# Ordering of the in-place decay exponentials on the scalar engine in the pipelined RWKV-7 recurrence

A Trainium2 kernel in raw Bass, reviewed for correctness before it was run.

## The reference

~~~python
import math
import jax, jax.numpy as jnp
from jax import lax
import numpy as np
D_MODEL = 2048
BATCH = 1
SEQ = 512
DEPTH = 2
DEC_BATCH = 8
DEC_SEQ = 4
PAST_LEN = 4096
PAGE_SIZE = 128
N_MIXERS = 2
N_RWKV = (DEPTH + 1) // 2
N_HGRN = DEPTH // 2
RWKV_HEAD = 64
RWKV_HEADS = D_MODEL // RWKV_HEAD
RWKV_DECAY_LORA = max(32, int(round(1.8 * D_MODEL ** 0.5 / 32)) * 32)
RWKV_AAA_LORA = max(32, int(round(1.8 * D_MODEL ** 0.5 / 32)) * 32)
RWKV_MV_LORA = max(32, int(round(1.3 * D_MODEL ** 0.5 / 32)) * 32)
RWKV_GN_EPS = 1e-5 * RWKV_HEAD
N_SHIFT_MIX = 6
HGRN_EXPAND = 128
HGRN_HEADS = D_MODEL // HGRN_EXPAND
HGRN_DK = HGRN_EXPAND
HGRN_DV = D_MODEL // HGRN_HEADS
HGRN_CHUNK = 64
NORM_EPS = 1e-6
GATE_FLOOR = 1e-30
kernel_name = 'hybrid_rwkv7_hgrn2_decode_step'
def rms_norm(x, w):
    x32 = x.astype(jnp.float32)
    y = x32 * lax.rsqrt(jnp.mean(x32 * x32, axis=-1, keepdims=True) + NORM_EPS)
    return (y * w.astype(jnp.float32)).astype(x.dtype)
def rwkv7_mix(x, shift_prev, wkv_prev, v_first, vres, mu, w_in, w0, w1, w2, a0, a1, a2,
              k_k, k_a, r_k, ln_w, ln_b, w_o):
    B, T, D = x.shape
    f32 = jnp.float32
    x_prev = jnp.concatenate([shift_prev[:, None, :].astype(x.dtype), x[:, :-1]], axis=1)
    xs = x[:, :, None, :] + (x_prev - x)[:, :, None, :] * mu
    proj = jnp.einsum('btnd,nde->btne', xs[:, :, :4], w_in)
    r, k, v, z = proj[:, :, 0], proj[:, :, 1], proj[:, :, 2], proj[:, :, 3]
    xv, xw, xa = xs[:, :, 2], xs[:, :, 4], xs[:, :, 5]
    w_log = -jax.nn.softplus(-(w0 + jnp.tanh(xw @ w1) @ w2)) - 0.5
    decay = jnp.exp(-jnp.exp(w_log.astype(f32)))
    if vres is None:
        v_first = v
    else:
        v0, v1, v2 = vres
        v = v + (v_first - v) * jax.nn.sigmoid(v0 + (xv @ v1) @ v2)
    a = jax.nn.sigmoid(a0 + (xa @ a1) @ a2)
    heads = lambda t: t.reshape(B, T, RWKV_HEADS, RWKV_HEAD).astype(f32)
    kk = heads(k * k_k)
    kk = kk / jnp.maximum(jnp.sqrt(jnp.sum(kk * kk, axis=-1, keepdims=True)), 1e-12)
    k = k * (1.0 + (a - 1.0) * k_a)
    rh, kh, vh, ah, wh = heads(r), heads(k), heads(v), heads(a), heads(decay)
    bh = kk * ah
    def step(S, inp):
        r_t, w_t, k_t, v_t, kk_t, b_t = inp
        sa = jnp.einsum('bhvk,bhk->bhv', S, -kk_t)
        S = S * w_t[:, :, None, :] + sa[..., None] * b_t[:, :, None, :] + v_t[..., None] * k_t[:, :, None, :]
        return S, jnp.einsum('bhvk,bhk->bhv', S, r_t)
    tm = lambda t: jnp.moveaxis(t, 1, 0)
    S_fin, y = lax.scan(step, wkv_prev.astype(f32), (tm(rh), tm(wh), tm(kh), tm(vh), tm(kk), tm(bh)))
    y = jnp.moveaxis(y, 0, 1)
    mean = jnp.mean(y, axis=-1, keepdims=True)
    var = jnp.mean(jnp.square(y - mean), axis=-1, keepdims=True)
    y = ((y - mean) * lax.rsqrt(var + RWKV_GN_EPS)).reshape(B, T, D) * ln_w + ln_b
    bonus = jnp.sum(rh * kh * r_k, axis=-1, keepdims=True) * vh
    y = y + bonus.reshape(B, T, D)
    out = (y.astype(x.dtype) * jax.nn.silu(z)) @ w_o
    return out, x[:, -1], S_fin, v_first
def hgrn2_mix(x, S_prev, lb, w_in, norm_w, w_o):
    B, T, D = x.shape
    f32 = jnp.float32
    q, f_logit, i, z = jnp.split(x @ w_in, 4, axis=-1)
    f_logit = f_logit.astype(f32)
    f = lb + (1.0 - lb) * jax.nn.sigmoid(f_logit)
    log_f = jnp.log(jnp.maximum(f, GATE_FLOOR))
    k = (1.0 - lb) * jax.nn.sigmoid(-f_logit)
    q = jax.nn.silu(q.astype(f32)) * HGRN_DK ** -0.5
    c = math.gcd(T, HGRN_CHUNK)
    nc = T // c
    chunks = lambda t, d: t.reshape(B, nc, c, HGRN_HEADS, d).transpose(1, 0, 3, 2, 4)
    qc, kc = chunks(q, HGRN_DK), chunks(k, HGRN_DK)
    vc = chunks(i.astype(f32), HGRN_DV)
    gc = jnp.cumsum(chunks(log_f, HGRN_DK), axis=3)
    mask = jnp.tril(jnp.ones((c, c), dtype=bool))[:, :, None]
    def chunk_step(S, inp):
        q_c, k_c, v_c, G = inp
        diff = G[:, :, :, None, :] - G[:, :, None, :, :]
        dec = jnp.where(mask, jnp.exp(jnp.minimum(diff, 0.0)), 0.0)
        A = jnp.einsum('bhtd,bhsd,bhtsd->bhts', q_c, k_c, dec)
        o = jnp.einsum('bhts,bhse->bhte', A, v_c) + jnp.einsum('bhtd,bhde->bhte', q_c * jnp.exp(G), S)
        G_last = G[:, :, -1:, :]
        S = jnp.exp(G_last[:, :, 0, :, None]) * S + jnp.einsum('bhsd,bhse->bhde', k_c * jnp.exp(G_last - G), v_c)
        return S, o
    S_fin, o = lax.scan(chunk_step, S_prev.astype(f32), (qc, kc, vc, gc))
    o = o.transpose(1, 0, 3, 2, 4).reshape(B, T, HGRN_HEADS, HGRN_DV)
    o = o * lax.rsqrt(jnp.mean(o * o, axis=-1, keepdims=True) + NORM_EPS) * norm_w
    out = (o.reshape(B, T, D).astype(x.dtype) * jax.nn.silu(z)) @ w_o
    return out, S_fin
def setup_inputs(seed: int = 0) -> dict:
    key = jax.random.key(seed)
    ks = jax.random.split(key, 32)
    f32 = jnp.float32
    D = D_MODEL
    nrm = lambda kk, shape, s: s * jax.random.normal(kk, shape, f32)
    return {
        'x_prompt': nrm(ks[0], (BATCH, SEQ, D), 1.0),
        'x_sample': nrm(ks[1], (DEC_BATCH, DEC_SEQ, D), 1.0),
        'state_rwkv_shift': nrm(ks[2], (N_RWKV, DEC_BATCH, D), 1.0),
        'state_rwkv_wkv': nrm(ks[3], (N_RWKV, DEC_BATCH, RWKV_HEADS, RWKV_HEAD, RWKV_HEAD), 0.5),
        'state_hgrn': nrm(ks[4], (N_HGRN, DEC_BATCH, HGRN_HEADS, HGRN_DK, HGRN_DV), 0.5),
        'norm_pre': 1.0 + nrm(ks[5], (DEPTH, D), 0.02),
        'norm_post': 1.0 + nrm(ks[6], (DEPTH, D), 0.02),
        'rwkv_mu': jax.random.uniform(ks[7], (N_RWKV, N_SHIFT_MIX, D), f32),
        'rwkv_w_in': nrm(ks[8], (N_RWKV, 4, D, D), D ** -0.5),
        'rwkv_w0': jax.random.uniform(ks[9], (N_RWKV, D), f32, -4.0, 1.0),
        'rwkv_w1': nrm(ks[10], (N_RWKV, D, RWKV_DECAY_LORA), D ** -0.5),
        'rwkv_w2': nrm(ks[11], (N_RWKV, RWKV_DECAY_LORA, D), 0.1 * RWKV_DECAY_LORA ** -0.5),
        'rwkv_a0': nrm(ks[12], (N_RWKV, D), 0.1),
        'rwkv_a1': nrm(ks[13], (N_RWKV, D, RWKV_AAA_LORA), D ** -0.5),
        'rwkv_a2': nrm(ks[14], (N_RWKV, RWKV_AAA_LORA, D), RWKV_AAA_LORA ** -0.5),
        'rwkv_v0': nrm(ks[15], (N_RWKV - 1, D), 0.1),
        'rwkv_v1': nrm(ks[16], (N_RWKV - 1, D, RWKV_MV_LORA), D ** -0.5),
        'rwkv_v2': nrm(ks[17], (N_RWKV - 1, RWKV_MV_LORA, D), RWKV_MV_LORA ** -0.5),
        'rwkv_k_k': 0.85 + nrm(ks[18], (N_RWKV, D), 0.05),
        'rwkv_k_a': 1.0 + nrm(ks[19], (N_RWKV, D), 0.05),
        'rwkv_r_k': nrm(ks[20], (N_RWKV, RWKV_HEADS, RWKV_HEAD), 0.1),
        'rwkv_ln_w': 1.0 + nrm(ks[21], (N_RWKV, D), 0.02),
        'rwkv_ln_b': nrm(ks[22], (N_RWKV, D), 0.01),
        'rwkv_w_o': nrm(ks[23], (N_RWKV, D, D), D ** -0.5),
        'hgrn_w_in': nrm(ks[24], (N_HGRN, D, 4 * D), D ** -0.5),
        'hgrn_lb_logits': nrm(ks[25], (N_HGRN, HGRN_HEADS * HGRN_DK), 0.5),
        'hgrn_norm_w': 1.0 + nrm(ks[26], (N_HGRN, HGRN_DV), 0.02),
        'hgrn_w_o': nrm(ks[27], (N_HGRN, D, D), D ** -0.5),
    }
def reference(x_prompt, x_sample, state_rwkv_shift, state_rwkv_wkv, state_hgrn,
              norm_pre, norm_post, rwkv_mu, rwkv_w_in, rwkv_w0, rwkv_w1, rwkv_w2,
              rwkv_a0, rwkv_a1, rwkv_a2, rwkv_v0, rwkv_v1, rwkv_v2, rwkv_k_k, rwkv_k_a,
              rwkv_r_k, rwkv_ln_w, rwkv_ln_b, rwkv_w_o, hgrn_w_in, hgrn_lb_logits,
              hgrn_norm_w, hgrn_w_o):
    lb_soft = jax.nn.softmax(hgrn_lb_logits.astype(jnp.float32), axis=0)
    lower_bounds = jnp.cumsum(lb_soft, axis=0) - lb_soft[0]
    def trunk(x, shift0, wkv0, hgrn0):
        shifts, wkvs, hgrns = [], [], []
        v_first = None
        for layer in range(DEPTH):
            j = layer // N_MIXERS
            h = rms_norm(x, norm_pre[layer])
            if layer % N_MIXERS == 0:
                vres = None if j == 0 else (rwkv_v0[j - 1], rwkv_v1[j - 1], rwkv_v2[j - 1])
                out, sh, st, v_first = rwkv7_mix(
                    h, shift0[j], wkv0[j], v_first, vres, rwkv_mu[j], rwkv_w_in[j],
                    rwkv_w0[j], rwkv_w1[j], rwkv_w2[j], rwkv_a0[j], rwkv_a1[j], rwkv_a2[j],
                    rwkv_k_k[j], rwkv_k_a[j], rwkv_r_k[j], rwkv_ln_w[j], rwkv_ln_b[j], rwkv_w_o[j])
                shifts.append(sh.astype(x.dtype))
                wkvs.append(st.astype(x.dtype))
            else:
                out, st = hgrn2_mix(h, hgrn0[j], lower_bounds[j], hgrn_w_in[j], hgrn_norm_w[j], hgrn_w_o[j])
                hgrns.append(st.astype(x.dtype))
            x = x + rms_norm(out, norm_post[layer])
        return x, jnp.stack(shifts), jnp.stack(wkvs), jnp.stack(hgrns)
    B = x_prompt.shape[0]
    dt = x_prompt.dtype
    zero_shift = jnp.zeros((N_RWKV, B, D_MODEL), dt)
    zero_wkv = jnp.zeros((N_RWKV, B, RWKV_HEADS, RWKV_HEAD, RWKV_HEAD), dt)
    zero_hgrn = jnp.zeros((N_HGRN, B, HGRN_HEADS, HGRN_DK, HGRN_DV), dt)
    y_prompt, p_shift, p_wkv, p_hgrn = trunk(x_prompt, zero_shift, zero_wkv, zero_hgrn)
    y_sample, s_shift, s_wkv, s_hgrn = trunk(x_sample, state_rwkv_shift, state_rwkv_wkv, state_hgrn)
    return (y_prompt, y_sample, p_shift, p_wkv, p_hgrn, s_shift, s_wkv, s_hgrn)
_drawn_inputs = setup_inputs
def setup_inputs(seed=0):
    import zlib
    import numpy as np
    out = dict(_drawn_inputs(seed))
    spreads = {}
    factors = {'norm_post': 2.768,
     'rwkv_w1': 7.069,
     'rwkv_w2': 7.203,
     'rwkv_ln_w': 3.422,
     'rwkv_ln_b': 6.774,
     'hgrn_norm_w': 5.279}
    for name, (base, spread) in spreads.items():
        noise = np.random.default_rng([zlib.crc32(name.encode()), seed]).standard_normal(out[name].shape)
        drawn = base * np.exp(spread * noise) if base else spread * noise
        out[name] = __import__('jax').numpy.asarray(drawn.astype(out[name].dtype))
    for name, factor in factors.items():
        out[name] = (out[name] * factor).astype(out[name].dtype)
    return out
~~~

## The kernel before

This version failed with a data race:

~~~text
RaceCondition: Single-core race (core 0)
WRITE(c_cs) without proper synchronization with prior op READ(c_cs) which is Activation instruction #284, but this WRITE is only synchronized with Activation instructions through #279.
Prior Instruction I-11821 : ACT Activation out=[dt.float32@c_We0_set:[[16, 128], [1, 8]]] in=[dt.float32@c_cs_set+63:[[544, 128], [64, 8]], 0, -0.6065306663513184, 0] func=ActivationFunctionType.Exp  update:S[c_We]++1
Current Instruction I-11824 : ACT Activation out=[dt.float32@c_cs_set:[[544, 128], [1, 544]]] in=[dt.float32@c_cs_set:[[544, 128], [1, 544]], 0, -0.6065306663513184, 0] func=ActivationFunctionType.Exp  update:S[c_W]++1
~~~

Parts that the change does not touch are left out, as marked.

~~~python
from collections import namedtuple
from contextlib import ExitStack
import numpy as np
import concourse.bass as bass
from concourse import mybir
ALU = mybir.AluOpType
ACT = mybir.ActivationFunctionType
F32 = mybir.dt.float32
F32R = mybir.dt.float32r
P = 128
D = 2048
KT = D // P
SEQ = 512
NB, DS = 8, 4
SMP = NB * DS
T = SEQ + SMP
TH = T // 2
LORA = 96
HD = 64
C = 64
NCH = SEQ // C
NORM_EPS = 1e-6
GN_EPS = 1e-5 * HD
GATE_FLOOR = 1e-30
LN_SPLIT = 2.0 ** -50
KK_SCALE = 2.0 ** 20
DECAY = float(np.exp(np.float32(-0.5)))
RWKV_LEVELS = (1, 2, 4, 8, 16, 32)
HGRN_LEVELS = (1, 2, 4, 8, 16, 32)
PAR = ["pre0", "pre1", "post0", "post1", "mu0", "mu1", "mu2", "mu3", "mu4", "mu5", "w0", "a0",
       "k_k", "k_a", "r_k", "ln_w", "ln_b", "lb", "norm_w"]
NPAR = len(PAR)
# ... lines 33 to 46 left out
class Region:
    def __init__(self, nc, ctx, tag):
        self.nc, self.ctx, self.tag = nc, ctx, tag
    def sb(self, name, shape, dt=F32):
        return self.ctx.enter_context(self.nc.sbuf_tensor(f"{self.tag}_{name}", shape, dt))
    def ps(self, name, shape):
        return self.ctx.enter_context(self.nc.psum_tensor(f"{self.tag}_{name}", shape, F32))
    def sems(self, names):
        got = {n: self.ctx.enter_context(self.nc.semaphore(f"{self.tag}_{n}")) for n in names.split()}
# ... lines 56 to 72 left out
def rwkv_dense(nc, keep, lora, d):
    with ExitStack() as ctx:
        R = Region(nc, ctx, "ab")
# ... lines 76 to 99 left out
        NPRJ = 4
        PAIRS = KT // 2
        ALL = NPRJ * PAIRS
# ... lines 103 to 252 left out
def out_dense(nc, keep, d, tag, w_out, x_src, post, pre_next):
    with ExitStack() as ctx:
        R = Region(nc, ctx, tag)
# ... lines 256 to 274 left out
        PAIRS = KT // 2
# ... lines 276 to 399 left out
def rwkv_recurrence(nc, keep, lora, d):
    with ExitStack() as ctx:
        R = Region(nc, ctx, "c")
# ... lines 403 to 409 left out
        NL = len(RWKV_LEVELS)
# ... lines 411 to 413 left out
        S0 = sb("S0", [P, NB, HD])
        csx, sga, cs, Wi, ksq, rn, k2, rk, bb, rho, kkn = (
            sb(n, [P, T]) for n in ("csx", "sga", "cs", "Wi", "ksq", "rn", "k2", "rk", "bb", "rho", "kkn"))
        Wp, W, at, bt, kt = csx, cs, kkn, bb, k2
        bv = [sb(f"bv{b}", [P, T]) for b in range(2)]
        We = [sb(f"We{b}", [P, NCH + NB]) for b in range(2)]
        ybuf, yc, ysq, rs = (sb(n, [P, T]) for n in ("ybuf", "yc", "ysq", "rs"))
        MT, Mak, Mrb, Mrk, TiT, Ti, X = (sb(n, [P, SEQ]) for n in ("MT", "Mak", "Mrb", "Mrk", "TiT", "Ti", "X"))
# ... lines 422 to 431 left out
        s = R.sems("const_in r_in k_in v_in z_in w2_in S0_in zeroed "
                   "ss_mm ksq ssm lnk rn lora_w lora_a sgw sga scan csx Wi We Wp W kf k2 rk bonus_mm bv kkn bb rho "
                   "at bt kt at_b bds kds "
                   "r0_mm r0 ta_mm ta u0_mm u0 g_mm g wh_mm rhoe_mm rhoe chain_mm state y_mm y_ev eyed "
# ... lines 436 to 492 left out
            for sem in (s.yz_out, s.wp_out, s.ws_out):
                sp.wait_ge(sem, 16 * KT)
        @block.tensor
        def _(pe):
            def over_halves(lhsT, rhs):
                for a in range(2):
                    mm = pe.matmul(q[:, a, 0:TH], lhsT, rhs[:, a * TH:(a + 1) * TH], start=True, stop=True)
                return mm
            def stacked(out, lhsT, rhs, start=True, stop=True):
                for hh in range(2):
                    mm = pe.matmul(out[rows(hh)], lhsT[rows(hh)], rhs[rows(hh)], start=start, stop=stop,
                                   skip_group_check=not (start and stop))
                return mm
            def chunks(out, lhsT, rhs, c0=0):
                for c in range(c0, NCH):
                    mm = stacked(cut(out, c), cut(lhsT, c), cut(rhs, c))
                return mm
            def by_token(out, src):
                for c in range(NCH):
                    mm = stacked(cut(out, c), cut(src, c), k.eye)
                return mm
            def level_x(j, l):
                pe.wait_ge(s.ti, (NL - 1) * j + l)
                chunks(b1, MT, Ti).then_inc(s.x_mm, 1)
            def level_yt(j, l):
                pe.wait_ge(s.X, (NL - 1) * j + l)
                chunks(b0, X, TiT).then_inc(s.yt_mm, 1)
            def iterate(j, n):
                pe.wait_ge(s.sR if n == 0 else s.sU, j + 1 if n == 0 else 3 * j + n)
                stacked(cut(m_ps, 0), cut(Ms, 0), Rs if n == 0 else Us[(n - 1) % 2]).then_inc(s.sMU_mm, 1)
            pe.wait_ge(s.const_in, 16 * len(names))
            for i in range(-1, KT):
                j = i + 1
                back, front = i >= 0, j < KT
                if front:
                    pe.wait_ge(s.ksq, j + 1)
                    if i >= 1:
                        pe.wait_ge(s.lnv, i)
                    over_halves(k.bones[:, :], ksq).then_inc(s.ss_mm, 1)
                if back:
                    pe.wait_ge(s.mak, i + 1)
                    pe.wait_ge(s.vtok, i + 1)
                    chunks(b0, Mak, Vtok).then_inc(s.r0_mm, 1)
                if front:
                    pe.wait_ge(s.w2_in, 32 * (j + 1))
                    pe.wait_ge(s.ssm, j + 1)
                    over_halves(w2[:, 0, :], lora[0]).then_inc(s.lora_w, 1)
                if back:
                    pe.wait_ge(s.tit, (NL - 1) * (i + 1))
                    pe.wait_ge(s.atok, i + 1)
                    chunks(b1, TiT, Atok, 1).then_inc(s.ta_mm, 1)
                if front:
                    pe.wait_ge(s.sgw, j + 1)
                    over_halves(w2[:, 1, :], lora[1]).then_inc(s.lora_a, 1)
                if back:
                    pe.wait_ge(s.r0, i + 1)
                    chunks(b0, TiT, R0).then_inc(s.u0_mm, 1)
                    pe.wait_ge(s.ta, i + 1)
                    pe.wait_ge(s.btok, i + 1)
                    chunks(b1, TA, Btok, 1).then_inc(s.g_mm, 1)
                    pe.wait_ge(s.u0, i + 1)
                    pe.wait_ge(s.ktok, i + 1)
                    for c in range(NCH):
                        stacked(cut(b0, c), cut(Ktok, c), cut(Vtok, c), True, False)
                        mm = stacked(cut(b0, c), cut(Btok, c), cut(U0, c), False, True)
                    mm.then_inc(s.wh_mm, 1)
                    pe.wait_ge(s.g, i + 1)
                    pe.wait_ge(s.mrb, i + 1)
                    chunks(b1, TA, Mrb, 1).then_inc(s.rhoe_mm, 1)
                    pe.wait_ge(s.mrk, i + 1)
                for c in range(NCH):
                    if back:
                        if c:
                            pe.wait_ge(s.state, NCH * i + c)
                            stacked(cut(b0, c), cut(G, c), cut(S, c - 1)).then_inc(s.chain_mm, 1)
                        if c == 1:
                            pe.wait_ge(s.rhoe, i + 1)
                        stacked(cut(y_ps, c), cut(Vtok, c), cut(Mrk, c), True, False)
                        mm = stacked(cut(y_ps, c), cut(U0, c), cut(Mrb, c), False, c == 0)
                        if c:
                            mm = stacked(cut(y_ps, c), cut(S, c - 1), cut(rhoE, c), False, True)
                        if c == NCH - 1:
                            mm.then_inc(s.y_mm, 1)
                    if c == 2 and front:
                        pe.wait_ge(s.sga, j + 1)
                        pe.wait_ge(s.rk, j + 1)
                        over_halves(k.bones[:, :], rk).then_inc(s.bonus_mm, 1)
                if front:
                    pe.wait_ge(s.at, j + 1)
                    pe.wait_ge(s.bt, j + 1)
                    if back:
                        pe.wait_ge(s.state, NCH * (i + 1))
                    chunks(b0, bt, at).then_inc(s.mab_mm, 1)
                if back:
                    pe.wait_ge(s.y_ev, i + 1)
                    pe.wait_ge(s.sy, i + 1)
                    if front:
                        pe.wait_ge(s.bv, j + 1)
                    over_halves(k.center[:, :], ybuf).then_inc(s.mean_mm, 1)
                if front:
                    pe.wait_ge(s.kt, j + 1)
                    chunks(y_ps, kt, at).then_inc(s.mak_mm, 1)
                    pe.wait_ge(s.MT, j + 1)
                    level_x(j, 1)
                    pe.wait_ge(s.kds, j + 1)
                    pe.wait_ge(s.v_in, 16 * (j + 1))
                    if back:
                        pe.wait_ge(s.snew, i + 1)
                    win = slice(W0, T)
                    for n, (lhsT, rhs) in enumerate(((bt, at), (kt, at), (bt, rho), (kt, rho))):
                        stacked(cut(m_ps, n), lhsT[:, win], rhs[:, win])
                    for n, src in enumerate((bds[:, :], kds[:, :], vt[:, win])):
                        mm = stacked(cut(m_ps, 4 + n), src, k.eye)
                    mm.then_inc(s.sm_mm, 1)
                    level_yt(j, 1)
                    pe.wait_ge(s.mak, j + 1)
                    by_token(y_ps, bt).then_inc(s.btok_mm, 1)
                    level_x(j, 2)
                if back:
                    pe.wait_ge(s.ysq, i + 1)
                    pe.wait_ge(s.yc, i + 1)
                    over_halves(k.bones[:, :], ysq).then_inc(s.var_mm, 1)
                if front:
                    pe.wait_ge(s.btok, j + 1)
                    pe.wait_ge(s.rho, j + 1)
                    chunks(y_ps, bt, rho).then_inc(s.mrb_mm, 1)
                    level_yt(j, 2)
                    pe.wait_ge(s.stoks, j + 1)
                    pe.wait_ge(s.at_b, j + 1)
                    pe.wait_ge(s.S0_in, 16 * (j + 1))
                    stacked(cut(m_ps, 0), cut(Ms, 1), cut(toks, 2), True, False)
                    for b in range(NB):
                        mm = stacked(cut(m_ps, 0), cut(at_b, b), S0[:, b, :], False, b == NB - 1)
                    mm.then_inc(s.sR_mm, 1)
                    level_x(j, 3)
                    pe.wait_ge(s.mrb, j + 1)
                    by_token(y_ps, kt).then_inc(s.ktok_mm, 1)
                    level_yt(j, 3)
                    iterate(j, 0)
                    level_x(j, 4)
                    pe.wait_ge(s.ktok, j + 1)
                    chunks(y_ps, kt, rho).then_inc(s.mrk_mm, 1)
                    level_yt(j, 4)
                    iterate(j, 1)
                    level_x(j, 5)
                    pe.wait_ge(s.mrk, j + 1)
                    by_token(y_ps, at).then_inc(s.atok_mm, 1)
                    iterate(j, 2)
                    level_yt(j, 5)
                    pe.wait_ge(s.atok, j + 1)
                    by_token(y_ps, vt).then_inc(s.vtok_mm, 1)
                    pe.wait_ge(s.sU, 3 * j + 3)
                    stacked(m_ps[:, 0:SMP], cut(toks, 2), Ms[:, 3 * C + SMP:4 * C], True, False)
                    for b in range(NB):
                        cols = slice(DS * b, DS * b + DS)
                        stacked(m_ps[:, cols], S0[:, b, :], rho[:, SEQ + DS * b:SEQ + DS * b + DS], False, False)
                    stacked(m_ps[:, 0:SMP], Us[0], Ms[:, 2 * C + SMP:3 * C], False, True).then_inc(s.sy_mm, 1)
                    pe.wait_ge(s.sy, j + 1)
                    pe.wait_ge(s.Vm, j + 1)
                    pe.wait_ge(s.Um, j + 1)
                    stacked(m_ps, cut(toks, 1), Vm[:, :, :].rearrange("p b v -> p (b v)"), True, False)
                    stacked(m_ps, cut(toks, 0), Um[:, :, :].rearrange("p b v -> p (b v)"), False, True
                            ).then_inc(s.sd_mm, 1)
        @block.scalar
        def _(act):
            act.wait_ge(s.const_in, 16 * len(names))
            for i in range(-1, KT):
                j = i + 1
                back, front = i >= 0, j < KT
                if front:
                    w0, a0, k_k = (par(params, n, j) for n in ("w0", "a0", "k_k"))
                    act.wait_ge(s.k_in, 16 * (j + 1))
                    act.activation(ksq[:, :], kt_[:, :], ACT.Square, scale=k_k).then_inc(s.ksq, 1)
                    act.wait_ge(s.ssm, j + 1)
                    act.activation(rn[:, :], rn[:, :], ACT.Ln, scale=KK_SCALE).then_inc(s.lnk, 1)
                if back:
                    act.wait_ge(s.r0_mm, i + 1)
                    act.copy(R0[:, :], b0[:, :]).then_inc(s.r0, 1)
                if front:
                    act.wait_ge(s.lora_w, j + 1)
                    act.activation(halves(csx[:, :]), q[:, :, 0:TH], ACT.Sigmoid, bias=w0).then_inc(s.sgw, 1)
                if back:
                    act.wait_ge(s.ta_mm, i + 1)
                    act.copy(TA[:, C:], b1[:, C:]).then_inc(s.ta, 1)
                if front:
                    act.wait_ge(s.lora_a, j + 1)
                    act.activation(halves(sga[:, :]), q[:, :, 0:TH], ACT.Sigmoid, bias=a0).then_inc(s.sga, 1)
                if back:
                    act.wait_ge(s.u0_mm, i + 1)
                    act.copy(U0[:, :], b0[:, :]).then_inc(s.u0, 1)
                if front:
                    act.copy(by_chunk(TiT), each(k.eye)).then_inc(s.eyed, 1)
                    act.wait_ge(s.lnk, j + 1)
                    act.activation(rn[:, :], rn[:, :], ACT.Exp, scale=-0.5, bias=eps[:, 2:3]).then_inc(s.rn, 1)
                    act.wait_ge(s.csx, j + 1)
                    act.activation(Wi[:, :], cs[:, :], ACT.Exp, scale=DECAY).then_inc(s.Wi, 1)
                    We_j = We[j % 2]
                    act.activation(We_j[:, 0:NCH], cs[:, C - 1:SEQ:C], ACT.Exp, scale=-DECAY).then_inc(s.We, 1)
                    act.activation(We_j[:, NCH:], cs[:, SEQ + DS - 1:T:DS], ACT.Exp, scale=-DECAY).then_inc(s.We, 1)
                    act.activation(Wp[:, :], csx[:, :], ACT.Exp, scale=-DECAY).then_inc(s.Wp, 1)
                    act.activation(W[:, :], cs[:, :], ACT.Exp, scale=-DECAY).then_inc(s.W, 1)
                if back:
                    act.wait_ge(s.y_mm, i + 1)
                    act.copy(ybuf[:, 0:SEQ], y_ps[:, :]).then_inc(s.y_ev, 1)
                    act.wait_ge(s.mean_mm, i + 1)
                    act.activation(halves(ysq[:, :]), q[:, :, 0:TH], ACT.Square).then_inc(s.ysq, 1)
                    if i:
                        act.wait_ge(s.yz_out, 16 * i)
                    act.copy(halves(yc[:, :]), q[:, :, 0:TH]).then_inc(s.yc, 1)
                if front:
                    act.wait_ge(s.sMs, j + 1)
                    act.copy(toks[:, :], m_ps[:, 4 * C:7 * C]).then_inc(s.stoks, 1)
                    act.wait_ge(s.btok_mm, j + 1)
                    act.copy(Btok[:, :], y_ps[:, :]).then_inc(s.btok, 1)
                if back:
                    act.wait_ge(s.var_mm, i + 1)
                    act.activation(halves(rs[:, :]), q[:, :, 0:TH], ACT.Ln, scale=1.0 / HD, bias=eps[:, 1:2]
                                   ).then_inc(s.lnv, 1)
                    act.wait_ge(s.lnv, i + 1)
                    act.activation(rs[:, :], rs[:, :], ACT.Exp, scale=-0.5).then_inc(s.rs, 1)
                if front:
                    act.wait_ge(s.sR_mm, j + 1)
                    act.copy(Rs[:, :], cut(m_ps, 0)).then_inc(s.sR, 1)
                    act.wait_ge(s.ktok_mm, j + 1)
                    act.copy(Ktok[:, :], y_ps[:, :]).then_inc(s.ktok, 1)
                    act.wait_ge(s.atok_mm, j + 1)
                    act.copy(Atok[:, :], y_ps[:, :]).then_inc(s.atok, 1)
                    act.wait_ge(s.vtok_mm, j + 1)
                    act.copy(Vtok[:, :], y_ps[:, :]).then_inc(s.vtok, 1)
                    act.wait_ge(s.sy_mm, j + 1)
                    act.copy(ybuf[:, SEQ:T], m_ps[:, 0:SMP]).then_inc(s.sy, 1)
        @block.gpsimd
        def _(pool):
            for t in (at_b, bds, kds):
                pool.memset(t[:, :], 0.0).then_inc(s.zeroed, 1)
            pool.wait_ge(s.const_in, 16 * len(names))
            seq = k.seq[:, :].unsqueeze(2).broadcast_to([P, NB, HD])
            for j in range(KT):
                pool.wait_ge(s.We, 2 * j + 2)
                pool.wait_ge(s.S0_in, 16 * (j + 1))
                if j:
                    pool.wait_ge(s.ws_out, 16 * j)
                pool.tensor_tensor(Sd[:, :, :], S0[:, :, :],
                                   We[j % 2][:, NCH:].unsqueeze(2).broadcast_to([P, NB, HD]), ALU.mult).then_inc(s.Sd, 1)
                pool.wait_ge(s.stoks, j + 1)
                pool.tensor_tensor(Vm[:, :, :], cut(toks, 2).unsqueeze(1).broadcast_to([P, NB, HD]), seq, ALU.mult
                                   ).then_inc(s.Vm, 1)
                pool.wait_ge(s.sU, 3 * j + 3)
                pool.tensor_tensor(Um[:, :, :], Us[0][:, :].unsqueeze(1).broadcast_to([P, NB, HD]), seq, ALU.mult
                                   ).then_inc(s.Um, 1)
        @block.vector
        def _(dve):
            def link(i, c):
                dve.wait_ge(s.chain_mm, (NCH - 1) * i + c)
                dve.scalar_tensor_tensor(cut(S, c), cut(b0, c), We[i % 2][:, c:c + 1], cut(S, c), ALU.mult, ALU.add
                                         ).then_inc(s.state, 1)
            def mask_x(j, l):
                dve.wait_ge(s.x_mm, (NL - 1) * j + l)
                dve.tensor_tensor(by_chunk(X), by_chunk(b1), each(lev[l]), ALU.mult).then_inc(s.X, 1)
            def add_tit(j, l):
                dve.wait_ge(s.yt_mm, (NL - 1) * j + l)
                dve.tensor_tensor(TiT[:, :], b0[:, :], TiT[:, :], ALU.add).then_inc(s.tit, 1)
            def turn_ti(j, l):
                if l:
                    dve.wait_ge(s.tit, (NL - 1) * j + l)
                else:
                    dve.wait_ge(s.tit0, j + 1)
                dve.transpose(Ti[:, :], TiT[:, :]).then_inc(s.ti, 1)
            def sample_u(j, n):
                dve.wait_ge(s.sMU_mm, 3 * j + n + 1)
                dve.tensor_tensor(Us[n % 2][:, :], cut(m_ps, 0), Rs[:, :], ALU.add).then_inc(s.sU, 1)
            dve.wait_ge(s.const_in, 16 * len(names))
            dve.wait_ge(s.zeroed, 3)
            for i in range(-1, KT):
                j = i + 1
                back, front = i >= 0, j < KT
                if front:
                    k_k, k_a, r_k = (par(params, n, j) for n in ("k_k", "k_a", "r_k"))
                    dve.wait_ge(s.ss_mm, j + 1)
                    dve.tensor_scalar(halves(rn[:, :]), q[:, :, 0:TH], 1e-24, None, ALU.max).then_inc(s.ssm, 1)
                    dve.wait_ge(s.sgw, j + 1)
                    dve.tensor_tensor_scan(cs[:, :], k.reset[:, :], csx[:, :], 0.0, ALU.mult, ALU.add
                                           ).then_inc(s.scan, 1)
                    dve.wait_ge(s.scan, j + 1)
                    dve.tensor_tensor(csx[:, :], cs[:, :], csx[:, :], ALU.subtract).then_inc(s.csx, 1)
                if back:
                    dve.wait_ge(s.g_mm, i + 1)
                    dve.tensor_tensor(by_chunk(G, 1), by_chunk(b1, 1), each(k.eye, 1), ALU.add).then_inc(s.g, 1)
                if front:
                    dve.wait_ge(s.sga, j + 1)
                    dve.tensor_scalar(k2[:, :], sga[:, :], 1.0, k_a, ALU.subtract, ALU.mult).then_inc(s.kf, 1)
                if back:
                    dve.wait_ge(s.wh_mm, i + 1)
                    if i:
                        dve.wait_ge(s.wp_out, 16 * i)
                    dve.tensor_tensor(by_chunk(S), by_chunk(b0), We[i % 2][:, 0:NCH].unsqueeze(2).broadcast_to([P, NCH, HD]),
                                      ALU.mult).then_inc(s.state, 1)
                if front:
                    dve.wait_ge(s.k_in, 16 * (j + 1))
                    dve.wait_ge(s.kf, j + 1)
                    dve.scalar_tensor_tensor(k2[:, :], k2[:, :], 1.0, kt_[:, :], ALU.add, ALU.mult).then_inc(s.k2, 1)
                if back:
                    dve.wait_ge(s.rhoe_mm, i + 1)
                    dve.tensor_tensor(rhoE[:, C:], b1[:, C:], rho[:, C:SEQ], ALU.add).then_inc(s.rhoe, 1)
                if front:
                    dve.wait_ge(s.r_in, 16 * (j + 1))
                    dve.wait_ge(s.k2, j + 1)
                    dve.scalar_tensor_tensor(rk[:, :], rt[:, :], r_k, k2[:, :], ALU.mult, ALU.mult).then_inc(s.rk, 1)
                if back:
                    link(i, 1)
                if front:
                    dve.wait_ge(s.rn, j + 1)
                    dve.scalar_tensor_tensor(kkn[:, :], kt_[:, :], k_k, rn[:, :], ALU.mult, ALU.mult).then_inc(s.kkn, 1)
                if back:
                    link(i, 2)
                if front:
                    dve.wait_ge(s.kkn, j + 1)
                    dve.tensor_tensor(bb[:, :], kkn[:, :], sga[:, :], ALU.mult).then_inc(s.bb, 1)
                if back:
                    link(i, 3)
                if front:
                    dve.wait_ge(s.Wp, j + 1)
                    dve.scalar_tensor_tensor(at[:, :], kkn[:, :], -1.0, Wp[:, :], ALU.mult, ALU.mult).then_inc(s.at, 1)
                if back:
                    link(i, 4)
                if front:
                    dve.wait_ge(s.Wi, j + 1)
                    dve.wait_ge(s.bb, j + 1)
                    dve.tensor_tensor(bt[:, :], bb[:, :], Wi[:, :], ALU.mult).then_inc(s.bt, 1)
                if back:
                    link(i, 5)
                if front:
                    dve.tensor_tensor(kt[:, :], k2[:, :], Wi[:, :], ALU.mult).then_inc(s.kt, 1)
                if back:
                    link(i, 6)
                if front:
                    dve.wait_ge(s.bonus_mm, j + 1)
                    dve.wait_ge(s.v_in, 16 * (j + 1))
                    dve.tensor_tensor(halves(bv[j % 2][:, :]), q[:, :, 0:TH], halves(vt[:, :]), ALU.mult).then_inc(s.bv, 1)
                if back:
                    link(i, 7)
                if front:
                    We4 = We[j % 2][:, NCH:].unsqueeze(2).broadcast_to([P, NB, DS])
                    four = "p (b j) -> p b j"
                    dve.wait_ge(s.W, j + 1)
                    dve.tensor_tensor(rho[:, :], rt[:, :], W[:, :], ALU.mult).then_inc(s.rho, 1)
                    dve.wait_ge(s.at, j + 1)
                    dve.tensor_copy(at_b[:, :].rearrange("p (b x) -> p b x", b=NB)[:, :, SMP:SMP + DS],
                                    at[:, SEQ:T].rearrange(four, j=DS)).then_inc(s.at_b, 1)
                    dve.wait_ge(s.We, 2 * j + 2)
                    dve.wait_ge(s.bt, j + 1)
                    dve.tensor_tensor(bds[:, SMP:C].rearrange(four, j=DS), bt[:, SEQ:T].rearrange(four, j=DS), We4,
                                      ALU.mult).then_inc(s.bds, 1)
                    dve.wait_ge(s.kt, j + 1)
                    dve.tensor_tensor(kds[:, SMP:C].rearrange(four, j=DS), kt[:, SEQ:T].rearrange(four, j=DS), We4,
                                      ALU.mult).then_inc(s.kds, 1)
                    dve.wait_ge(s.mab_mm, j + 1)
                    dve.tensor_tensor(by_chunk(MT), by_chunk(b0), each(k.strict), ALU.mult).then_inc(s.MT, 1)
                    dve.wait_ge(s.eyed, j + 1)
                    dve.copy_predicated(by_chunk(TiT), each(lev[0]).bitcast(mybir.dt.int32), by_chunk(b0)).then_inc(s.tit0, 1)
                    turn_ti(j, 0)
                    dve.wait_ge(s.mak_mm, j + 1)
                    dve.tensor_tensor(by_chunk(Mak), by_chunk(y_ps), each(k.strict), ALU.mult).then_inc(s.mak, 1)
                    mask_x(j, 1)
                    dve.wait_ge(s.sm_mm, j + 1)
                    dve.tensor_tensor(Ms[:, :], m_ps[:, 0:4 * C], k.s_mask[:, :], ALU.mult).then_inc(s.sMs, 1)
                    add_tit(j, 1)
                    turn_ti(j, 1)
                    mask_x(j, 2)
                    dve.wait_ge(s.mrb_mm, j + 1)
                    dve.tensor_tensor(by_chunk(Mrb), by_chunk(y_ps), each(k.incl), ALU.mult).then_inc(s.mrb, 1)
                    add_tit(j, 2)
                    turn_ti(j, 2)
                    mask_x(j, 3)
                    add_tit(j, 3)
                    turn_ti(j, 3)
                if back:
                    dve.wait_ge(s.rs, i + 1)
                    dve.wait_ge(s.yc, i + 1)
                    dve.scalar_tensor_tensor(yc[:, :], yc[:, :], par(params, "ln_w", i), rs[:, :], ALU.mult, ALU.mult
                                             ).then_inc(s.yn, 1)
                if front:
                    sample_u(j, 0)
                    mask_x(j, 4)
                if back:
                    dve.wait_ge(s.yn, i + 1)
                    dve.scalar_tensor_tensor(yc[:, :], yc[:, :], par(params, "ln_b", i), bv[i % 2][:, :], ALU.add, ALU.add
                                             ).then_inc(s.yb, 1)
                if front:
                    dve.wait_ge(s.mrk_mm, j + 1)
                    dve.tensor_tensor(by_chunk(Mrk), by_chunk(y_ps), each(k.incl), ALU.mult).then_inc(s.mrk, 1)
                    add_tit(j, 4)
                    turn_ti(j, 4)
                    sample_u(j, 1)
                    mask_x(j, 5)
                if back:
                    dve.wait_ge(s.yb, i + 1)
                    dve.wait_ge(s.z_in, 16 * (i + 1))
                    dve.tensor_tensor(yc[:, :], yc[:, :], zs[:, :], ALU.mult).then_inc(s.yz, 1)
                if front:
                    sample_u(j, 2)
# ... lines 894 to 898 left out
def hgrn(nc, keep, d):
    with ExitStack() as ctx:
        R = Region(nc, ctx, "e")
# ... lines 902 to 920 left out
        S = sb("S", [P, P])
# ... lines 922 to 925 left out
        HL = len(HGRN_LEVELS)
# ... lines 927 to 939 left out
        NLV = HL + 2
# ... lines 941 to 996 left out
        def _(pe):
# ... lines 998 to 1028 left out
            def level_mm(e, n):
                bk = bank[n % 2]
                if n == 0:
# ... lines 1032 to 1034 left out
                    K, Q = kg, qs
# ... lines 1036 to 1043 left out
                else:
                    K, Q = Kx[n % 2], Qx[n % 2]
# ... lines 1046 to 1096 left out
            def steps(e):
                L = lambda n: (lambda: level_mm(e, n))
# ... lines 1099 to 1419 left out
def constants():
# ... lines 1421 to 1426 left out
    t["eps"] = np.tile(np.array([NORM_EPS, GN_EPS, 10 * np.log(2.0), 0.0]), (P, 1))
# ... lines 1428 to 1451 left out
    t["reset"] = np.tile(reset, (P, 1))
# ... lines 1453 to 1463 left out
def program(nc, d, col):
    with ExitStack() as ctx:
        R = Region(nc, ctx, "keep")
# ... lines 1467 to 1469 left out
        with ExitStack() as first:
            L = Region(nc, first, "rwkv")
# ... lines 1472 to 1477 left out
def kernel(**inputs):
# ... lines 1479 to 1482 left out
    def give(name, a):
        a = np.ascontiguousarray(a)
        arrays["in_" + name] = a
        return nc.dram_tensor("in_" + name, a.shape, mybir.dt.from_np(a.dtype), kind="ExternalInput").ap()
    def make(name, shape, kind="ExternalOutput"):
        if kind:
            return nc.dram_tensor(name, shape, F32, kind=kind).ap()
        return nc.dram_tensor(name, shape, F32).ap()
# ... lines 1491 to 1540 left out
~~~

## The change

The recurrence keeps SBUF small by reusing buffers: `W` is the same tensor as `cs`, `Wp` as `csx`, and `at`, `bt`, `kt` replace `kkn`, `bb`, `k2`. The scalar engine reads the cumulative log-decay `cs` for `Wi` and for both halves of `We`, then overwrites it with `W`. Two waits on the engine's own semaphores, `s.Wi` and `s.We`, now hold the overwrite until those reads have completed.

~~~diff
--- before.py
+++ after.py
@@ -689,8 +689,10 @@
                     We_j = We[j % 2]
                     act.activation(We_j[:, 0:NCH], cs[:, C - 1:SEQ:C], ACT.Exp, scale=-DECAY).then_inc(s.We, 1)
                     act.activation(We_j[:, NCH:], cs[:, SEQ + DS - 1:T:DS], ACT.Exp, scale=-DECAY).then_inc(s.We, 1)
                     act.activation(Wp[:, :], csx[:, :], ACT.Exp, scale=-DECAY).then_inc(s.Wp, 1)
+                    act.wait_ge(s.Wi, j + 1)
+                    act.wait_ge(s.We, 2 * j + 2)
                     act.activation(W[:, :], cs[:, :], ACT.Exp, scale=-DECAY).then_inc(s.W, 1)
                 if back:
                     act.wait_ge(s.y_mm, i + 1)
                     act.copy(ybuf[:, 0:SEQ], y_ps[:, :]).then_inc(s.y_ev, 1)
~~~

## The check

The check is the build for the chip, then a run in the instruction-level simulator with its race detector on. The run must end, and the outputs must be finite and agree with the reference within bounds. The ways it can end:

A. it passes
B. a data race: two accesses to the same memory (SBUF, PSUM or DRAM) that nothing orders, a PSUM bank conflict among them
C. a semaphore race: a wait that different increments can meet, or an increment or clear that is not ordered with a wait and can change what the wait sees
D. deadlock or hang: instructions wait on each other for ever, whether the build finds the cycle, the simulator stops, or the run times out
E. NaN or inf turns up in an output or on the way
F. wrong values: finite, but they differ from the reference by more than the check allows
G. a read of memory that was never written or still holds another tile's data, or an access out of bounds
H. the build refuses the kernel: no space, an operand or instruction that the hardware rules do not allow, or a check of the builder such as low-precision accumulation
I. the chip stops the program with an error

## The review, before the run

**The edited place.** `W` writes `cs`. Its scalar-engine readers are `Wi` and two strided `We` activations. `s.We` rises twice per trip, both times on ACT, so `act.wait_ge(s.We, 2 * j + 2)` covers both `We` reads and the earlier `Wi`. The DVE scan and subtraction on `cs` are covered by `act.wait_ge(s.csx, j + 1)`. The reported race is closed. The new waits need only increments issued earlier on the same engine, so they cannot deadlock.

**How far the old run got.** The report names `c_We0`, ACT #284, synchronized through #279. With no back-half instructions, five ACT instructions before the first `We` is the `sgw` sigmoid, which the `csx` chain orders. That is trip j=0, so nothing later in this recurrence has been exercised.

**Checked and safe**
- `csx`/`Wp`: the next `sgw` follows `lora_w`; PE has by then waited on `s.at`, hence on the DVE read of `Wp`.
- `cs`: the next scan follows `sgw`, behind PE's wait on `s.rho`.
- `We[b]`: the readers from two trips back precede DVE `csx`; the Pool reader is covered by PE's waits on `s.Vm` and `s.Um`.
- `q`: each of its six uses waits for the previous reader (`lnv`, `ssm`, `sgw`, `sga`, `bv`, `ysq`/`yc`). In the last trip `y_ev` covers `lnv`.
- `y_ps`: mak, btok, mrb, ktok, mrk, atok, vtok and y each wait for the preceding evacuation.
- `m_ps`: `stoks`, `sR`, `sU`, `sy` and `snew` serialise it; ACT's `toks` copy waits for `sMs`, so ACT and DVE do not read the bank together.
- `b1`: `X`, `ta`, `g`, `rhoe` order every reuse.
- `rho`: the `rhoe` read is ordered before the rewrite through PE's `s.rhoe` wait and `link(i, 2)`.
- Counts: `state` 8 per trip, `ti`, `X`, `tit` 5, `sU` 3, `We` 2, all matching their waits. PE, DVE and ACT orders show no cycle.
- PSUM groups: each start/accumulate sequence finishes before another group starts in its bank and quadrants.

**Same-engine reuse on DVE.** `bb` reads `kkn`, then `at` overwrites it having waited only for `s.Wp`, which carries DVE only through `csx`. `rk` reads `k2` and `kt` overwrites it, here behind the wait on `s.kkn`, which DVE raises after `rk`. In both cases the access patterns are identical. The old report named strided `We` rather than full-width `Wi`, which suggests that the detector tolerates identical patterns. That is not certain.

**Least trusted: `b0` at the trip boundary.** The last doubling level writes `b0` in `level_yt(j, 5)`. DVE reads it in `add_tit(j, 5)`. That call is not among the visible DVE lines, but `s.tit` must reach 5 per trip, so it must sit in the omitted tail, after `sample_u(j, 2)`.

PE's next write to `b0` is `chunks(b0, Mak, Vtok).then_inc(s.r0_mm, 1)` in the next iteration. Between those writes PE waits for `atok`, `sU >= 3j+3`, `sy`, `Vm`, `Um`, then `ksq`, `lnv`, `mak`, `vtok`:
- `sU` reaches DVE only through `sample_u(j, 2)`, which precedes `add_tit(j, 5)`.
- `Um` depends on that same `sU`; `Vm` depends on `stoks`.
- `vtok` and `sy` are ACT copies that wait only for PE.
- `mak` is from earlier in the trip.

The needed wait, `pe.wait_ge(s.tit, (NL - 1) * (i + 1))`, comes only after `r0_mm`, before `ta_mm`. For i=0 PE must see `tit >= 5` before touching `b0`, and nothing visible establishes it.

A hidden input-load chain through `k_in` and `ksq` might cover some trips. At i=15 there is no front half, so `r0_mm` has only `mak` and `vtok` in front of it. The PE write to `b0` is then unordered with the DVE read. As the Trainium skill's "PSUM — Partial Sum Buffer" page states, the hardware does not arbitrate such bank overlaps.

**Numerics.** The change only delays an instruction and alters no value.

Chances: A 11%, B 80%, C 2%, D 2%, E 1%, F 2%, G 1%, H 0.5%, I 0.5%.
Forecast: B.

## The result

The version failed with a data race.

~~~text
PsumBankConflict: PSUM bank conflict (core 0): PE WRITE(c_b0) and the earlier DVE READ(c_b0) both use PSUM bank 2, partitions 0-31, and nothing orders them: the earlier instruction is DVE instruction #288 and engine PE is only synchronized with DVE instructions through #287. Two engines may not access one 2048-byte PSUM bank within the same 32-partition quadrant at the same time, reads included and whether or not their bytes overlap (here partitions 0-127 on DVE and 0-63 on PE): the bank is one single-ported RAM per partition and the hardware does not arbitrate. On trn2 the NEFF runs to completion and NRT reports TRAINIUM_NC_ERROR_TYPE_PSUM_COLLISION (NRT_EXEC_COMPLETED_WITH_ERR, code 1004), a colliding read can return corrupted data and a colliding Activation or DVE write is mostly dropped; measured for every pairing of a PE write, an Activation read or write and a DVE read or write in one block, clean across quadrants and across banks. Order the two with a semaphore wait, or put them on different banks. (neuron-cc's scheduler fences such pairs, in a pass concourse does not run; Tile serializes the accesses to each PSUM bank.)
Prior Instruction I-12811 : DVE TensorTensor wait:S[c_yt_mm]>=5 out=[dt.float32@c_TiT_set:[[512, 128], [1, 512]]] in=[dt.float32@c_b0_set:[[512, 128], [1, 512]], dt.float32@c_TiT_set:[[512, 128], [1, 512]]] op=AluOpType.add  update:S[c_tit]++1
Current Instruction I-2692 :  PE Matmult wait:S[c_vtok]>=1 out=[dt.float32@c_b0_set:[[512, 64], [1, 64]]] in=[dt.float32@c_Vtok_set:[[512, 64], [1, 64]], dt.float32@c_Mak_set:[[512, 64], [1, 64]]] start_tensor_calc=True stop_tensor_calc=True tile_size=(64, 64) tile_position=(0, 0) 
~~~

## The repair

A later version passed the same check. Against the failing version:

~~~diff
--- before.py
+++ after.py
@@ -526,25 +526,25 @@
                 back, front = i >= 0, j < KT
                 if front:
                     pe.wait_ge(s.ksq, j + 1)
                     if i >= 1:
                         pe.wait_ge(s.lnv, i)
                     over_halves(k.bones[:, :], ksq).then_inc(s.ss_mm, 1)
                 if back:
                     pe.wait_ge(s.mak, i + 1)
                     pe.wait_ge(s.vtok, i + 1)
+                    pe.wait_ge(s.tit, (NL - 1) * (i + 1))
                     chunks(b0, Mak, Vtok).then_inc(s.r0_mm, 1)
                 if front:
                     pe.wait_ge(s.w2_in, 32 * (j + 1))
                     pe.wait_ge(s.ssm, j + 1)
                     over_halves(w2[:, 0, :], lora[0]).then_inc(s.lora_w, 1)
                 if back:
-                    pe.wait_ge(s.tit, (NL - 1) * (i + 1))
                     pe.wait_ge(s.atok, i + 1)
                     chunks(b1, TiT, Atok, 1).then_inc(s.ta_mm, 1)
                 if front:
                     pe.wait_ge(s.sgw, j + 1)
                     over_halves(w2[:, 1, :], lora[1]).then_inc(s.lora_a, 1)
                 if back:
                     pe.wait_ge(s.r0, i + 1)
                     chunks(b0, TiT, R0).then_inc(s.u0_mm, 1)
                     pe.wait_ge(s.ta, i + 1)
~~~

## Which parts matter

Each of these was run through the same check:

- only the part of the repair at lines 535 to 535 (from `chunks(b0, Mak, Vtok).then_inc(s.r0_mm, 1)`) of the failing version: passed the check
- only the part of the repair at lines 541 to 541 (from `pe.wait_ge(s.tit, (NL - 1) * (i + 1))`) of the failing version: failed with a data race, as before

## Why

**The fault.** `b0` is one PSUM bank wide (512 fp32 columns, 2048 bytes) and is reused throughout the recurrence. Two of its uses meet at a trip boundary with nothing that orders them.

The earlier use is the DVE read in `dve.tensor_tensor(TiT[:, :], b0[:, :], TiT[:, :], ALU.add).then_inc(s.tit, 1)`. The tool prints it with `wait:S[c_yt_mm]>=5`. The code computes that threshold as `(NL - 1) * j + l`, and NL is 6, so 5·0 + 5 gives j = 0, level 5. This is the last doubling level of the first trip.

The later use is `chunks(b0, Mak, Vtok).then_inc(s.r0_mm, 1)`, printed with `wait:S[c_vtok]>=1`. The threshold `i + 1` makes this i = 0. Its output covers 64 columns on partitions 0-63, so it is the first chunk and first half of that call.

**What PE knew at that point.** After `level_yt(0, 5)` PE waits for:
- `atok`, then `s.sU` at `3 * j + 3` = 3;
- `sy`, `Vm` and `Um`;
- in the next iteration `ksq`, `mak` and `vtok` (`lnv` is skipped, because it needs `i >= 1`).

`atok`, `vtok` and `sy` are ACT copies of PE results, and `mak` is an earlier DVE product. The latest DVE fact among the visible waits is `sU >= 3`, which `sample_u(0, 2)` raises. The tool says PE is synchronized through DVE #287 and that the read is #288. This fits #287 being `sample_u(0, 2)` with the level-5 add directly behind it, although the tail holding that add is left out above.

A wait with the right count existed: `pe.wait_ge(s.tit, (NL - 1) * (i + 1))`, which is 5 at i = 0. It stood before `ta_mm`, where it protects PE's read of `TiT`. The overwrite of `b0` comes earlier in PE's order.

**Relation to the change under review.** The two added ACT waits order the overwrite of `cs`, and the earlier report did not return. The `b0` lines are untouched by that change. The first race had stopped the check before it reached them.

**The repair.** The added line puts the `tit` wait in front of the `r0_mm` matmuls. `tit` rises once for each of levels 1 to 5, so 5(i + 1) means that trip i's last add has completed. This is a real ordering, not a silenced check. It closes no cycle: the add's own wait is on `yt_mm`, which PE raises in the previous iteration, and the version with this line ran to the end.

The other half of the repair deletes the later wait. The runs of parts decide: the addition alone passed, and the deletion alone failed with a data race as before. The deletion is tidying. PE's matmuls start in program order, so the earlier wait at the same threshold also stands before `ta_mm`, and the version without the later wait passed.

**Not settled.** The run stopped at its first conflict, so whether later trips would also have been reported is not run. Which of the two added ACT waits is needed was not tested separately.

## On a chip

It can do harm on a chip. The PE write covers columns that the DVE add may still have to read, and the Trainium skill's "PSUM — Partial Sum Buffer" page states that the hardware does not arbitrate such an overlap: the run completes with error 1004 and a colliding read mostly returns wrong data, here into `TiT`. How often the two would really overlap in time on silicon is not shown.

## The review in hindsight

The review was right in letter and in place. The deciding step was to list every PE wait between `level_yt(j, 5)` and the next write to `b0`, and to ask for each one which DVE instruction it proves complete. It found that "`sU` reaches DVE only through `sample_u(j, 2)`, which precedes `add_tit(j, 5)`", and that the `tit` wait "comes only after `r0_mm`, before `ta_mm`".

It also inferred the unseen `add_tit(j, 5)` from the count of five `tit` increments per trip. The tool's `c_yt_mm>=5` confirms that instruction.

One small weakness: it allowed that a hidden chain through `k_in` and `ksq` "might cover some trips" and rested its firmest statement on i=15. The report came at i=0, so no such chain ordered the two there. The review had already written that for i=0 "nothing visible establishes it", so the forecast did not depend on the weaker point.

## What to carry to other kernels

When a PSUM bank is reused, find the last access to it by each other engine, reads and writes alike, and check that the writing engine has waited on the completion of each before the write. A wait for the right semaphore that stands a few instructions later, for a different operand, does not protect this write. Check the trip boundary of a software-pipelined loop in particular, where the last use of one trip meets the first use of the next. After a fix for a first reported race, review the code that the earlier run never reached, since the detector stops at the first conflict.
